# A change to a kernel

A Trainium2 kernel in Tile for eight cores. Each change is traced through the code before it is run; then its result is given, and at the end why.

## The inputs

From the reference program:

~~~python
D_MODEL = 2048
BATCH = 1
SEQ = 512
DEPTH = 1
CHUNK = 64
EPS = 1e-6
A_HEADS = 8
A_HEAD_DIM = 128
A_WIDTH = A_HEADS * A_HEAD_DIM
B_HEADS = 8
B_HEAD_DIM = 128
B_WIDTH = B_HEADS * B_HEAD_DIM
Q_RANK = 512
KV_RANK = 256
IDX_HEADS = 16
IDX_DIM = 128
TOPK_MAX = 256
Q_BLOCK = 128
REL_BUCKETS = 32
REL_MAX_DIST = 128
SPLIT_SIZES = (A_WIDTH, A_WIDTH, A_WIDTH, A_WIDTH,
               Q_RANK, KV_RANK, IDX_DIM, IDX_HEADS, B_WIDTH,
               D_MODEL, D_MODEL)
SPLIT_POINTS = tuple(sum(SPLIT_SIZES[:i + 1]) for i in range(len(SPLIT_SIZES) - 1))
IN_WIDTH = sum(SPLIT_SIZES)
kernel_name = 'hgrn2_dsa_gated_hybrid_block'
F32 = jnp.float32
_drawn_inputs = setup_float32
def setup_float32(seed: int = 0) -> dict:
    key = jax.random.key(0)
    ks = jax.random.split(key, 20)
    nrm = lambda k, shape, scale: jax.random.normal(k, shape, F32) * scale
    return {
        'x': nrm(ks[0], (BATCH, SEQ, D_MODEL), 1.0),
        'norm_w': 1.0 + nrm(ks[1], (DEPTH, D_MODEL), 0.02),
        'w_in': nrm(ks[2], (DEPTH, D_MODEL, IN_WIDTH), D_MODEL ** -0.5),
        'lb_table': nrm(ks[3], (DEPTH + 1, A_WIDTH), 0.1),
        'gnorm_a': 1.0 + nrm(ks[4], (DEPTH, A_HEAD_DIM), 0.02),
        'q_norm_w': 1.0 + nrm(ks[5], (DEPTH, Q_RANK), 0.02),
        'kv_norm_w': 1.0 + nrm(ks[6], (DEPTH, KV_RANK), 0.02),
        'w_uq': nrm(ks[7], (DEPTH, Q_RANK, B_WIDTH), Q_RANK ** -0.5),
        'w_qidx': nrm(ks[8], (DEPTH, Q_RANK, IDX_HEADS * IDX_DIM), Q_RANK ** -0.5),
        'w_ukv': nrm(ks[9], (DEPTH, KV_RANK, 2 * B_WIDTH), KV_RANK ** -0.5),
        'kidx_norm_w': 1.0 + nrm(ks[10], (DEPTH, IDX_DIM), 0.02),
        'kidx_norm_b': nrm(ks[11], (DEPTH, IDX_DIM), 0.02),
        'w_pa': nrm(ks[12], (DEPTH, A_WIDTH, D_MODEL), A_WIDTH ** -0.5),
        'w_pb': nrm(ks[13], (DEPTH, B_WIDTH, D_MODEL), B_WIDTH ** -0.5),
        'w_out': nrm(ks[14], (DEPTH, D_MODEL, D_MODEL), D_MODEL ** -0.5),
        'rel_bias': nrm(ks[15], (REL_BUCKETS, B_HEADS), 0.5),
        'final_norm_w': 1.0 + nrm(ks[16], (D_MODEL,), 0.02),
    }
def setup_float32(seed=0):
    import zlib
    import numpy as np
    out = dict(_drawn_inputs(seed))
    spreads = {}
    factors = {'norm_w': 4.827,
     'lb_table': 8.0,
     'gnorm_a': 8.0,
     'q_norm_w': 8.0,
     'kv_norm_w': 8.0,
     'kidx_norm_w': 8.0,
     'kidx_norm_b': 8.0,
     'rel_bias': 3.052,
     'final_norm_w': 2.902}
    for name, (base, spread) in spreads.items():
        noise = np.random.default_rng([zlib.crc32(name.encode()), seed]).standard_normal(out[name].shape)
        drawn = base * np.exp(spread * noise) if base else spread * noise
        out[name] = __import__('jax').numpy.asarray(drawn.astype(out[name].dtype))
    for name, factor in factors.items():
        out[name] = (out[name] * factor).astype(out[name].dtype)
    return out
def setup_inputs():
    return {k: jnp.asarray(v).astype(jnp.bfloat16) for k, v in setup_float32(0).items()}
~~~

## The kernel

This version passes the check below. Parts that the changes do not touch are left out, as marked.

~~~python
import math
import numpy as np
import ml_dtypes
from concourse import mybir, bass
from concourse.libnrt import PhysicalAddress, get_dma_mask_from_physical, logical_to_physical_core_id
F32 = mybir.dt.float32
F32R = mybir.dt.float32r
BF = mybir.dt.bfloat16
I32 = mybir.dt.int32
U16 = mybir.dt.uint16
ALU = mybir.AluOpType
ACT = mybir.ActivationFunctionType
# ... lines 13 to 61 left out
def kernel(tc, ins, outs):
# ... lines 63 to 75 left out
    def at(t, fn):
        plan.append((t, len(plan), fn))
    with tc.sbuf_pool(name="wp", bufs=12) as wp, tc.sbuf_pool(name="cst", bufs=1) as cst, \
# ... lines 79 to 125 left out
        wc = []
        L = {}
        def load_main(off, nm):
            t = W([128, 16, 128], nm)
            load(t[:], w_in[0, :, bass.ds(pid * 128 + off, 128)].rearrange("(k p) f -> p k f", p=128))
            L[nm] = t
        def load_m(off, nm, hs=(0, 1)):
            L.setdefault(nm, [])
            for hf in hs:
                t = W([128, 8, 256], f"{nm}{hf}")
                L["last"] = load(t[:], w_in[0, 1024 * hf:1024 * (hf + 1), bass.ds(pid * 256 + off, 256)].rearrange("(k p) f -> p k f", p=128))
                L[nm].append(t)
        def load_wc(i):
# ... lines 139 to 146 stand in the diff
                for lo, n, src in VROWS[1:]:
                    if lo >= 25:
                        src = src[bass.ds(pid * 128, 128)]
                    nc.sync.dma_start(out=vrow[lo:lo + n, :], in_=src.rearrange("(k p) -> k p", p=128))
        nw = cst.tile([128, 16], F32, name="nw")
        vf = cst.tile([128, 11], F32, name="vf")
        nhalf = cst.tile([128, 4], F32, name="nhalf")
        V.memset(nhalf[:], -0.5)
        sdiv = cst.tile([64, 3], F32, name="sdiv")
        V.memset(sdiv[:, 0:1], 1.0 / 512)
        V.memset(sdiv[:, 1:2], 1.0 / 256)
        V.memset(sdiv[:, 2:3], 1.0 / 128)
# ... lines 159 to 170 stand in the diff
                L["wqi"].append(t)
            load_main(0, "w_q")
            pen2 = cst.tile([128, 256], F32, name="pen2")
            inv = cst.tile([128, 512], BF, name="inv")
            for hf in range(2):
                nc.sync.dma_start(out=pen2[64 * hf:64 * hf + 64, :], in_=d_pen[bass.ds(pid, 1), 256 * hf:256 * hf + 256].to_broadcast([64, 256]))
            nc.sync.dma_start(out=inv[:], in_=d_inv[bass.ds(pid, 1), :].to_broadcast([128, 512]))
            L["pen2"], L["inv"] = pen2, inv
            oneh = cst.tile([32, 576], BF, name="oneh")
            nc.sync.dma_start(out=oneh[:], in_=d_onehot[bass.ds(pid, 1), :, :].rearrange("o b u -> (o b) u"))
            rb = cst.tile([32, 8], BF, name="rb")
            nc.sync.dma_start(out=rb[:], in_=ins["rel_bias"][:, :])
            L["oneh"], L["rb"] = oneh, rb
            masks = cst.tile([128, 6, 32], U16, name="masks")
            nc.sync.dma_start(out=masks[:], in_=d_mask[:, :, :])
            L["masks"] = masks
            L["wukv"] = []
            for k in range(2):
                t = cst.tile([128, 2048], BF, name=f"wukv{k}")
                load(t[:], ins["w_ukv"][0, 128 * k:128 * (k + 1), :])
                L["wukv"].append(t)
            L["wuq"] = []
            for k in range(2):
                t = W([128, 2, 1024], f"wuq{k}")
                load(t[:], ins["w_uq"][0, 256 * k:256 * (k + 1), :].rearrange("(k p) f -> p k f", p=128))
                L["wuq"].append(t)
# ... lines 197 to 205 stand in the diff
                L[nm] = t
        def loads5():
            L["wo"] = []
            for k in range(2):
                t = W([128, 8, 256], f"wo{k}")
                load(t[:], ins["w_out"][0, 1024 * k:1024 * (k + 1), :].rearrange("(k p) f -> p k f", p=128))
                L["wo"].append(t)
            xc = sb.tile([128, 4, 256], BF, name="xc")
            nc.sync.dma_start(out=xc[:], in_=ins["x"][0, :, bass.ds(pid * 256, 256)].rearrange("(b p) f -> p b f", p=128))
            fnw = cst.tile([128, 256], BF, name="fnw")
            nc.sync.dma_start(out=fnw[:], in_=ins["final_norm_w"][:].partition_broadcast(128))
            L["xc"], L["fnw"] = xc, fnw
        def rsqrt(o, v, P, n):
            G.tensor_tensor(out=o, in0=v, in1=nhalf[0:P, 0:n], op=ALU.pow)
        with tc.collective(replica_groups=ALL8, shared_outs=[kall[:], ckall[:], hTh[0][:], hTh[1][:], yy[:], bgT[:], mah[0][:], mah[1][:], zsall[0][:], zsall[1][:]], sems=13) as cc:
# ... lines 221 to 226 left out
            HL = sb.tile([128, 16, 2, 64], BF, name="HL", tag="T4b")
# ... lines 228 to 256 left out
            S.copy(HL[:, 8:16, 0, :], xw[:, 8:16, :])
            for hf in range(2):
                ks = slice(8 * hf, 8 * hf + 8)
                hl_op = V.tensor_tensor(out=HL[:, ks, 1, :], in0=xw[:, ks, :], in1=HL[:, ks, 0, :], op=ALU.subtract)
                if hf == 0:
                    L["hT_trig"] = hl_op.ins
            em = sb.tile([64, 1], F32, name="em")
            V.tensor_scalar(out=em[:], in0=mse[:], scalar1=EPS, scalar2=None, op0=ALU.mult)
            c1 = bank(pb, "c1")
            c2 = bank(pb, "c2")
            def cmm(k):
                l = HL[:, k, :, :]
# ... lines 269 to 275 stand in the diff
            V.tensor_copy(vf[:], vp[:, 16:27])
            V.tensor_scalar(out=vf[:, 8:9], in0=vf[:, 8:9], scalar1=0.5, scalar2=None, op0=ALU.mult)
            V.tensor_tensor(out=lbd[:, 0:1], in0=vf[:, 9:10], in1=vf[:, 10:11], op=ALU.subtract)
            S.activation(out=lbd[:, 1:2], in_=lbd[:, 0:1], func=ACT.Sigmoid)
            S.activation(out=lbd[:, 2:3], in_=lbd[:, 0:1], func=ACT.Sigmoid, scale=-1.0)
            loads2()
            sma = L["sma"] = sb.tile([128, 2, 512], F32, name="sma", tag="T4a")
            aps = [bank(pm, f"sma{j}") for j in range(2)]
            def ma_mm(j, k0, k1):
                for k in range(k0, k1):
                    T.matmul(aps[j][:], L["w_ma"][k // 8][:, k % 8, 128 * j:128 * j + 128], hTv[k // 8][:, :, k % 8, :], start=(k == 0), stop=(k == 15))
                if k1 == 16:
# ... lines 288 to 304 stand in the diff
                    def go():
                        if i == 0:
                            st["ps"] = bank(pm, nm)
                        for k in range(16 * i // n, 16 * (i + 1) // n):
                            T.matmul(st["ps"][:], wget(k), hTv[k // 8][:, :, k % 8, :], start=(k == 0), stop=(k == 15))
                        if i == n - 1:
                            post(st["ps"])
                    return go
                for i in range(n):
                    at(t0 + dt * i, step(i))
            def m_gate(t0, nm, dst, wn, dts=(0.53, 0.53)):
                def post(j):
                    def go(ps):
                        if j == 0 and nm not in L:
                            L[nm] = sb.tile([128, 2, 512], F32, name=nm, tag=dst)
                        S.activation(out=L[nm][:, j, :], in_=ps[:], func=ACT.Tanh, scale=0.5)
                    return go
                for j in range(2):
                    main_T(t0[j], nm, lambda k, j=j: L[wn][k // 8][:, k % 8, 128 * j:128 * j + 128], post(j), dt=dts[j])
# ... lines 324 to 336 left out
            def cnorm():
# ... lines 338 to 355 left out
            def ctransk():
# ... lines 357 to 363 left out
                bcast(0, kall[:], khl[:].rearrange("p a t -> p (a t)"))
                L["tk"] = tk
            def ctransq():
                tk = L["tk"]
                tq = bank(pt, "tq")
                for k in range(4):
                    T.transpose(tq[:, 64 * k:64 * k + 64], c_sb[:, 128 * k:128 * k + 128], ident[0:64, 0:64])
                V.tensor_tensor(out=cq32[:], in0=tq[:, 0:256].rearrange("p (a t) -> p a t", a=4), in1=vf[:, 0:4].unsqueeze(2).to_broadcast([128, 4, 64]), op=ALU.mult)
                V.tensor_copy(cqh[:, 0], cq32[:])
                V.tensor_tensor(out=cqh[:, 1], in0=cq32[:], in1=cqh[:, 0], op=ALU.subtract)
                V.tensor_tensor(out=ck[:], in0=tk[:, 64:192].rearrange("p (a t) -> p a t", a=2), in1=vf[:, 4:6].unsqueeze(2).to_broadcast([128, 2, 64]), op=ALU.mult)
                bcast(1, ckall[:], ck[:].rearrange("p a t -> p (a t)"))
# ... lines 376 to 384 stand in the diff
                        L["qi"] = sb.tile([128, 2, 16, 64], BF, name="qi", tag="T4e")
                    qi = L["qi"]
                    ps = bank(pb, f"qi{qd}")
                    for h in range(4):
                        n = 0
                        for k in range(4):
                            for a in range(2):
                                T.matmul(ps[:, 64 * h:64 * h + 64], L["wqi"][qd][:, k, 128 * h:128 * h + 128], cqh[:, a, k, :], start=(n == 0), stop=(n == 7))
                                n += 1
                    psv = ps[:, 0:256].rearrange("p (h t) -> p h t", h=4)
                    S.copy(qi[:, 0, 4 * qd:4 * qd + 4, :], psv)
                    V.tensor_tensor(out=qi[:, 1, 4 * qd:4 * qd + 4, :], in0=psv, in1=qi[:, 0, 4 * qd:4 * qd + 4, :], op=ALU.subtract)
                return go
            def score(i):
                def go():
                    qi = L["qi"]
                    ps = bank(pb, f"sc{i}")
                    for n, (a, b) in enumerate(((0, 0), (0, 1), (1, 0))):
                        T.matmul(ps[:], qi[:, a, 2 * i:2 * i + 2, :], kav[:, :, b, :], start=(n == 0), stop=(n == 2))
                    if i == 0:
                        L["acc"] = sb.tile([128, 512], F32, name="acc", tag="T2a")
                    acc = L["acc"]
                    if i == 0:
                        V.tensor_scalar(out=acc[:], in0=ps[:], scalar1=0.0, scalar2=wsel[:, i:i + 1], op0=ALU.max, op1=ALU.mult)
                    else:
                        rl = rot.tile([128, 512], F32, name="rl", tag="r2k", bufs=2)
# ... lines 411 to 420 stand in the diff
            oth = sb.tile([128, 128], F32, name="oth")
            thr = sb.tile([128, 1], F32, name="thr")
            selm = sb.tile([128, 512], BF, name="selm")
            def foldf():
                ps = bank(pb, "fold")
                T.matmul(ps[:], fold, L["acc"][:], start=True, stop=True)
                L["fold"] = ps
                V.tensor_tensor(out=sk[0:64, :], in0=ps[0:64, 0:256], in1=L["pen2"][0:64, :], op=ALU.add)
                V.tensor_tensor(out=sk[64:128, :], in0=ps[64:128, 256:512], in1=L["pen2"][64:128, :], op=ALU.add)
            def rnd(it):
                def go():
                    cur = sk if it == 0 else wk
                    V.max(m8[:, 8 * it:8 * it + 8], cur[:])
                    if it < 15:
                        V.match_replace(wk[:], m8[:, 8 * it:8 * it + 8], cur[:], 2 * NEG)
                return go
            def thresh():
                V.tensor_copy(oth[0:64, :], m8[64:128, :])
                V.tensor_copy(oth[64:128, :], m8[0:64, :])
                rev = bass.AP(oth[:].tensor, oth[:].offset + 127, [list(oth[:].ap[0]), [-1, 128]])
# ... lines 441 to 448 stand in the diff
            TE = TK + RD * 16
            TA = TE + 1.2
            at(TE, thresh)
            cum = sb.tile([128, 512], F32, name="cum")
            kA = sb.tile([128, 512], BF, name="kA", tag="mt0")
            qA = sb.tile([128, 512], BF, name="qA", tag="mt1")
            vA = sb.tile([128, 4, 128], BF, name="vA")
            A256 = sb.tile([128, 2, 256], BF, name="A256")
            A128 = sb.tile([128, 2, 128], BF, name="A128")
            Ad = sb.tile([128, 4, 128], BF, name="Ad")
            def post_f(ps):
                sg = sb.tile([128, 512], F32, name="sg", tag="a2", bufs=2)
                S.activation(out=sg[:], in_=ps[:], func=ACT.Sigmoid)
                L["sg"] = sg
            def post_f2():
                f = sb.tile([128, 512], F32, name="f", tag="a2", bufs=2)
                V.tensor_scalar(out=f[:], in0=L["sg"][:], scalar1=lbd[:, 2:3], scalar2=lbd[:, 1:2], op0=ALU.mult, op1=ALU.add)
                lf = sb.tile([128, 512], F32, name="lf", tag="a2", bufs=2)
                S.activation(out=lf[:], in_=f[:], func=ACT.Ln)
                S.activation(out=lbd[:, 3:4], in_=lbd[:, 0:1], func=ACT.Tanh)
                L["f"], L["lf"] = f, lf
            def post_f3():
                V.tensor_scalar(out=kA[:], in0=L["f"][:], scalar1=-1.0, scalar2=1.0, op0=ALU.mult, op1=ALU.add)
# ... lines 472 to 485 stand in the diff
                        L["vps"] = bank(pm, "m_i")
                    vps = L["vps"]
                    for k in range(16):
                        for a in range(2):
                            T.matmul(vps[64 * a:64 * a + 64, 128 * b:128 * b + 128], hTv[k // 8][:, 2 * b + a, k % 8, :], L["w_i"][:, k, :], start=(k == 0), stop=(k == 15))
                    if b == 3:
# ... lines 492 to 498 stand in the diff
                    bp = bank(pt, f"bp{a}")
                    T.matmul(bp[0:8, 0:n], L["rb"][:], L["oneh"][:, lo:lo + n], start=True, stop=True)
                    S.copy(bv[:, lo:lo + n], bp[0:8, 0:n])
                d_bv = dr.tile([8, 576], BF, name="d_bv")
                nc.sync.dma_start(out=d_bv[:], in_=bv[:])
                L["d_bv"] = d_bv
            def bias2():
                d_bv = L["d_bv"]
                bias = sb.tile([128, 4, 512], BF, name="bias", tag="T4e")
                for h in range(8):
                    src = d_bv[:]
# ... lines 510 to 517 stand in the diff
                for h in range(8):
                    n = 0
                    for k in range(4):
                        for a in range(2):
                            T.matmul(ps[:, 64 * h:64 * h + 64], L["wuq"][k // 2][:, k % 2, h * 128:(h + 1) * 128], cqh[:, a, k, :], start=(n == 0), stop=(n == 7))
                            n += 1
                psv = ps[:].rearrange("p (h t) -> p h t", h=8)
                S.copy(qt[:, 0], psv)
# ... lines 526 to 533 stand in the diff
                        L["wkT"] = sb.tile([128, 8, 256], BF, name="wkT", tag="T4c")
                    wukv = L["wukv"]
                    tp = pt.tile([128, 4, 256], BF, name="tp", tag="t")
                    for hh in range(4):
                        h = 4 * h2 + hh
                        for c in range(2):
# ... lines 540 to 547 stand in the diff
            def qcf(c):
                def go():
                    ps = bank(pb, f"qc{c}")
                    for h in range(8):
                        for a in range(2):
# ... lines 553 to 571 stand in the diff
                    ps = bank(pb, f"lg{i}")
                    for c in range(2):
                        T.matmul(ps[:], qc[:, c, 2 * i:2 * i + 2, :], ckv[:, :, c, :], start=(c == 0), stop=False)
                    T.matmul(ps[:], flip, L["bias"][:, i, :], start=False, stop=False)
# ... lines 576 to 582 stand in the diff
                    T.matmul(lg[i][:], negi, selm[:], start=False, stop=True)
                return go
            def mx_(i):
                def go():
                    ps = lg[i]
                    mx = rot.tile([128, 1], F32, name="mx", tag="mx", bufs=4)
                    V.reduce_max(out=mx[:], in_=ps[:], axis=AX.X, negate=True)
                    P = rot.tile([128, 512], BF, name="P", tag="r1k", bufs=4)
                    sm = rot.tile([128, 1], F32, name="sm", tag="sm", bufs=4)
                    S.activation(out=P[:], in_=ps[:], func=ACT.Exp, bias=mx[:], accum_out=sm[:])
                    L[f"P{i}"] = (P, sm)
                return go
            def pt_(i):
# ... lines 596 to 623 left out
                    for h in (2 * i, 2 * i + 1):
                        for c in range(2):
                            T.matmul(yo[:, 64 * h:64 * h + 64], L["wukv"][c][:, 256 * h + 128:256 * h + 256], pc[:, c, 64 * h:64 * h + 64], start=(c == 0), stop=(c == 1))
                return go
            for i in range(4):
                at(TA + 0.01 * i, mask_(i))
                at(TA + (0.1, 0.8, 1.5, 2.1)[i], mx_(i))
                at(TA + (2.0, 2.7, 3.4, 4.1)[i], pt_(i))
                at(TA + (3.4, 4.2, 5.0, 5.8)[i], pcf(i))
                at(TA + (4.0, 4.8, 5.6, 6.4)[i], yof(i))
            def ybf():
                yb = sb.tile([128, 512], BF, name="yb")
                V.tensor_tensor(out=yb[:], in0=L["yo"][:], in1=bgT[:].rearrange("p r t -> p (r t)"), op=ALU.mult)
# ... lines 637 to 645 stand in the diff
                th = rot.tile([128, 512], F32, name="th", tag="Db", bufs=4)
                S.activation(out=th[:], in_=ps[:], func=ACT.Tanh, scale=0.5)
                V.scalar_tensor_tensor(out=ga[:], in0=th[:], scalar=1.0, in1=ps[:], op0=ALU.add, op1=ALU.mult)
            def post_b(ps):
                th = rot.tile([128, 512], F32, name="th", tag="Db", bufs=4)
                S.activation(out=th[:], in_=ps[:], func=ACT.Tanh, scale=0.5)
                L["bth"] = (th, ps)
            def post_b2():
# ... lines 654 to 663 stand in the diff
                    cv = cum[:].rearrange("p (b two h) -> p b two h", two=2, h=h)
                    ref = cv[:, :, 0, h - 1:h].to_broadcast([128, nb, h])
                    D = rot.tile([128, nb, 2, h], F32, name="D", tag="Db", bufs=4)
                    G.tensor_tensor(out=D[:, :, 0, :], in0=ref, in1=cv[:, :, 0, :], op=ALU.subtract)
                    G.tensor_tensor(out=D[:, :, 1, :], in0=cv[:, :, 1, :], in1=ref, op=ALU.subtract)
                    L[f"D{h}"] = D
                return go
            def lev_e(li, h):
                def go():
                    D = L[f"D{h}"]
                    E = rot.tile([128, 256 // h, 2, h], BF, name="E", tag="E", bufs=9)
                    S.activation(out=E[:].rearrange("p b two h -> p (b two h)"), in_=D[:].rearrange("p b two h -> p (b two h)"), func=ACT.Exp)
                    L[f"E{h}"] = E
                return go
            def lev_m(li, h):
                def go():
                    E = L[f"E{h}"]
                    Gt = rot.tile([128, 512], BF, name="Gt", tag="Gt", bufs=4)
                    Gv = Gt[:].rearrange("p (b two h) -> p b two h", two=2, h=h)
                    kv_ = kA[:].rearrange("p (b two h) -> p b two h", two=2, h=h)
                    qv_ = qA[:].rearrange("p (b two h) -> p b two h", two=2, h=h)
                    G.tensor_tensor(out=Gv[:, :, 0, :], in0=kv_[:, :, 0, :], in1=E[:, :, 0, :], op=ALU.mult)
                    G.tensor_tensor(out=Gv[:, :, 1, :], in0=qv_[:, :, 1, :], in1=E[:, :, 1, :], op=ALU.mult)
                    L[f"Gt{h}"] = Gt
                return go
            def lev_p(li, h):
                def go():
                    Gt = L[f"Gt{h}"]
                    if h in (256, 64, 128, 4):
                        L["lvb"] = bank(pt, f"lv{h}")
                    ps = L["lvb"]
                    if h == 256:
                        for b in range(2):
                            T.matmul(ps[:, 256 * b:256 * b + 256], Gt[:, 128 * b:128 * b + 128], Gt[:, 256:512], start=True, stop=True)
                        S.copy(A256[:], ps[:].rearrange("p (b f) -> p b f", b=2))
                    elif h == 64:
                        for b in range(4):
                            T.matmul(ps[0:64, 128 * b + 64:128 * b + 128], Gt[:, 128 * b:128 * b + 64], Gt[:, 128 * b + 64:128 * b + 128], start=True, stop=True)
                    elif h == 32:
                        for b in range(4):
                            for a in range(2):
                                c0 = 128 * b + 64 * a
                                T.matmul(ps[64 * a:64 * a + 32, c0 + 32:c0 + 64], Gt[:, c0:c0 + 32], Gt[:, c0 + 32:c0 + 64], start=True, stop=True)
                        pv = ps[:].rearrange("p (b f) -> p b f", b=4)
                        S.copy(Ad[0:64, :, 64:128], pv[0:64, :, 64:128])
                        for a in range(2):
                            S.copy(Ad[64 * a:64 * a + 32, :, 64 * a + 32:64 * a + 64], pv[64 * a:64 * a + 32, :, 64 * a + 32:64 * a + 64])
                    elif h == 128:
                        for b in range(2):
                            T.matmul(ps[:, 128 * b:128 * b + 128], Gt[:, 256 * b:256 * b + 128], Gt[:, 256 * b + 128:256 * b + 256], start=True, stop=True)
                    else:
                        compact(ps, {16: 256, 8: 384, 4: 0, 2: 128, 1: 256}[h], Gt, Gt)
                        if h == 8:
                            S.copy(A128[:], ps[:, 0:256].rearrange("p (b f) -> p b f", b=2))
                            L["lvx"] = ps
                        if h == 1:
                            compact(ps, 384, kA, qA)
                            L["lvy"] = ps
                return go
            def compact(ps, c0, l, r):
                for b in range(4):
                    for q in range(4):
                        o = 128 * b + 32 * q
                        T.matmul(ps[32 * q:32 * q + 32, c0 + 32 * b:c0 + 32 * b + 32], l[:, o:o + 32], r[:, o:o + 32], start=True, stop=True,
                                 tile_position=(0, 32 * q))
            Ac = L["Ac"] = sb.tile([128, 4, 32], BF, name="Ac")
            def cpred(l, ps, c0):
                V.copy_predicated(Ac[:], L["masks"][:, l, :].unsqueeze(1).to_broadcast([128, 4, 32]), ps[:, c0:c0 + 128].rearrange("p (b f) -> p b f", b=4))
            def lev_cx():
                cpred(0, L["lvx"], 256)
                cpred(1, L["lvx"], 384)
            def lev_cy():
                for l, c0 in ((2, 0), (3, 128), (4, 256), (5, 384)):
                    cpred(l, L["lvy"], c0)
# ... lines 738 to 747 stand in the diff
                ops = bank(pt, "ops")
                for b in range(4):
                    terms = [(Ad[:, b, :], b)]
                    if b == 1:
                        terms.append((A128[:, 0, :], 0))
                    if b == 3:
                        terms.append((A128[:, 1, :], 2))
                    if b >= 2:
                        terms += [(A256[:, s_, 128 * (b - 2):128 * (b - 1)], s_) for s_ in range(2)]
                    for n, (l, s_) in enumerate(terms):
                        T.matmul(ops[:, 128 * b:128 * b + 128], l, vA[:, s_, :], start=(n == 0), stop=(n == len(terms) - 1))
                L["ops"] = ops
            def obr2():
# ... lines 761 to 764 left out
                    S.activation(out=sqo[:], in_=ops[:, 128 * b:128 * b + 128], func=ACT.Square, accum_out=so[:, b:b + 1])
                V.tensor_scalar(out=so[:], in0=so[:], scalar1=1.0 / 128, scalar2=EPS * 512, op0=ALU.mult, op1=ALU.add)
                ro = sb.tile([128, 4], F32, name="ro")
                rsqrt(ro[:], so[:], 128, 4)
                on = sb.tile([128, 4, 128], BF, name="on")
                V.tensor_tensor(out=on[:], in0=ops[:].rearrange("p (b f) -> p b f", b=4), in1=ro[:].unsqueeze(2).to_broadcast([128, 4, 128]), op=ALU.mult)
                L["on"] = on
            def yaf():
                tp = pt.tile([128, 4, 128], BF, name="otp", tag="t")
                for b in range(4):
                    T.transpose(tp[:, b, :], L["on"][:, b, :], identb)
                ya = sb.tile([128, 512], BF, name="ya")
                V.scalar_tensor_tensor(out=ya[:], in0=tp[:].rearrange("p b f -> p (b f)"), scalar=vf[:, 8:9], in1=L["ga"][:], op0=ALU.mult, op1=ALU.mult)
# ... lines 778 to 784 stand in the diff
            at(TY + 1, mtf)
            def paf(h):
                def go():
                    ps = bank(pm, "pa")
                    for j in range(2):
                        for k in range(8):
                            T.matmul(ps[:, 256 * j:256 * j + 256], L["w_pa"][:, k, 128 * j:128 * j + 128], yaall[:, k, 256 * h:256 * h + 256], start=(k == 0), stop=(k == 7))
                    hs = slice(256 * h, 256 * h + 256)
                    t1 = rot.tile([128, 2, 256], F32, name="t1", tag="Db", bufs=4)
                    V.scalar_tensor_tensor(out=t1[:], in0=L["sma"][:, :, hs], scalar=1.0, in1=ps[:].rearrange("p (j t) -> p j t", j=2), op0=ALU.add, op1=ALU.mult)
                    t1s[h] = t1
                return go
            def pbf(h):
                def go():
                    ybv = yball.rearrange("p r (h t) -> p r h t", h=8)
                    ps = bank(pm, "pbm")
                    for j in range(2):
                        for k in range(8):
                            T.matmul(ps[:, 256 * j:256 * j + 256], L["w_pb"][:, k, 128 * j:128 * j + 128], ybv[:, 4 * h:4 * h + 4, k, :], start=(k == 0), stop=(k == 7))
                    hs = slice(256 * h, 256 * h + 256)
                    t2 = rot.tile([128, 2, 256], F32, name="t2", tag="Db", bufs=4)
                    mt = sb.tile([128, 2, 256], BF, name=f"mt{h}", tag=f"mt{h}")
                    V.scalar_tensor_tensor(out=t2[:], in0=L["smb"][:, :, hs], scalar=1.0, in1=ps[:].rearrange("p (j t) -> p j t", j=2), op0=ALU.add, op1=ALU.mult)
# ... lines 808 to 814 stand in the diff
            at(TP + 6.3, pbf(1))
            plan.sort(key=lambda p: (p[0], p[1]))
            for _, _, fn in plan:
                fn()
            z = sb.tile([128, 4, 256], F32, name="z", tag="T4e")
            fin = sb.tile([128, 2, 2, 256], BF, name="fin", tag="T4c")
            wo, xc, fnw = L["wo"], L["xc"], L["fnw"]
            zs = [sb.tile([128, 2], F32, name=f"zs{h}") for h in range(2)]
            zr = [sb.tile([128, 2], F32, name=f"zr{h}") for h in range(2)]
            def warm(n):
                wps = bank(pt, "warm")
                for _ in range(n):
                    T.matmul(wps[:], identb, yball[:, 0, :], start=True, stop=True)
            def outp(h, mid=None):
                mav = mah[h][:].rearrange("p r (j t) -> p r j t", j=2)
                for b in range(2):
                    bb = 2 * h + b
                    ps = bank(pb, f"z{bb}")
                    for k in range(16):
                        T.matmul(ps[:, 0:256], mav[:, k // 2, k % 2, 128 * b:128 * b + 128], wo[k // 8][:, k % 8, :], start=(k == 0), stop=(k == 15))
                    V.scalar_tensor_tensor(out=z[:, bb, :], in0=ps[:, 0:256], scalar=0.5, in1=xc[:, bb, :], op0=ALU.mult, op1=ALU.add)
                    zq = rot.tile([128, 256], BF, name="zq", tag="zq", bufs=2)
                    S.activation(out=zq[:], in_=z[:, bb, :], func=ACT.Square, accum_out=zs[h][:, b:b + 1])
                    if b == 0 and mid:
                        mid()
                bcast(8 + h, zsall[h][:], zs[h][:])
            def norm(h):
                V.tensor_reduce(out=zr[h][:], in_=zsall[h][:].rearrange("p r b -> p b r"), axis=AX.X, op=ALU.add)
                V.tensor_scalar(out=zr[h][:], in0=zr[h][:], scalar1=1.0 / 2048, scalar2=EPS, op0=ALU.mult, op1=ALU.add)
                rsqrt(zr[h][:], zr[h][:], 128, 2)
# ... lines 845 to 847 left out
            def send(h):
                for arm in tc.SwitchCoreId([mybir.EngineType.Pool, mybir.EngineType.SP], n=ARMS):
                    rank = arm.logical % 8
                    dst = logical_to_physical_core_id((arm.logical - rank) % 128, arm.node_id_4 & 1, trn_type="TRN2")
                    free = get_dma_mask_from_physical(arm.pa.phys, dst)
                    mask = sum(1 << e for e in [e for e in range(16) if free >> e & 1][:NE])
                    pa = PhysicalAddress.from_phys(dst, node_id=arm.node_id_4)
                    cc.remote_dma(fa[:, h, rank, :], fin[:, h].rearrange("p b f -> p (b f)"), remote_sem=cc.sems[10 + h],
                                  pid=pa.pnc, routing_id=pa.rid, dma_engine_mask=mask)
                    if rank == 0:
                        cc.wait_inc(cc.sems[10 + h], 8 * NE, acquire=[fa[:, h]])
                        for b in range(2):
# ... lines 860 to 868 stand in the diff
~~~

## The check

Each version is built for the chip and then run in the instruction-level simulator with its race detector on. The run must end, and the outputs must be finite and agree with the reference within bounds. A version can fail by a data race, a semaphore race, a deadlock, NaN or inf, wrong values, a read of memory that it has not written, or a refusal by the build. The simulator fills memory that was never written with NaN and refuses most reads of bytes that still belong to an earlier tile. Tile gives a tile its slot at its first write; tiles of one tag take their slots in the order in which the code first writes them, while other ready work may be reordered; a deadlock over slots is found when the kernel is built. The race detector takes semaphore waits and drains, with what follows from them, as order. Queue order serves between TensorE's matmuls and transposes, except in the row-tile case below; on another engine it does not order a compute instruction's write after an earlier compute instruction's read, whatever the distance. It also counts as data races, when nothing orders them, two engines on one PSUM bank and 32-partition quadrant, reads included; two matmuls from different row tiles of one tiling mode into one bank and quadrant; and two Pool instructions in which different Q7 cores both read or both write the same 16 partitions, the cores being counted from each operand's start partition. A wait on an engine's compute instruction covers its earlier compute instructions. Most reads of SBUF or PSUM bytes last written under another tensor's name are refused, padding included.

## Change 1, to the kernel above

~~~diff
--- before.py
+++ after.py
@@ -139,8 +139,8 @@
             t = W([128, 2, 912], f"wc{i}")
             load(t[:], w_in[0, 256 * i:256 * (i + 1), 4096:5008].rearrange("(k p) f -> p k f", p=128))
             wc.append(t)
-        for i in range(4):
-            if i == 3:
+        for i in range(3):
+            if i == 2:
                 load_m(6032, "w_ma", (0,))
             load_wc(i)
             if i == 2:
@@ -159,12 +159,14 @@
         one1 = cst.tile([128, 1], F32, name="one1")
         V.memset(one1[:], 1.0)
         def loads2():
-            L["wqi"] = []
             load_m(6032, "w_ma", (1,))
             tc.add_manual_dep(L["last"].ins, L["hT_trig"].name, mybir.DependencyInfo(mybir.DependencyClass.Sync, mybir.DependencyReason.DATA), reason="send first")
-            for i in range(4, 8):
+            for i in range(3, 8):
                 load_wc(i)
+            load_m(8080, "w_mb")
+        def loads2b():
             load_main(1024, "w_f")
+            L["wqi"] = []
             for k in range(4):
                 t = W([128, 4, 512], f"wqi{k}")
                 load(t[:], ins["w_qidx"][0, :, 512 * k:512 * k + 512].rearrange("(k p) f -> p k f", p=128))
@@ -197,9 +199,8 @@
             load_main(2048, "w_i")
         def loads3():
             load_main(3072, "w_g")
+        def loads4():
             load_main(5008, "w_b")
-        def loads4():
-            load_m(8080, "w_mb")
             for nm in ("w_pa", "w_pb"):
                 t = W([128, 8, 256], nm)
                 load(t[:], ins[nm][0].rearrange("(k p) f -> p k f", p=128))
@@ -269,7 +270,7 @@
                 w = wc[k // 2]
                 T.matmul(c1[:], l, w[:, k % 2, 0:512], start=(k == 0), stop=(k == 15))
                 T.matmul(c2[:, 0:400], l, w[:, k % 2, 512:912], start=(k == 0), stop=(k == 15))
-            for k in range(6):
+            for k in range(4):
                 cmm(k)
             vp = pt.tile([128, 32], BF, name="vp", tag="t")
             T.transpose(vp[:, 0:27], vrow[0:27, :], identb[0:27, 0:27])
@@ -288,17 +289,18 @@
                     S.activation(out=sma[:, j, :], in_=aps[j][:], func=ACT.Tanh, scale=0.5)
             ma_mm(0, 0, 8)
             ma_mm(1, 0, 8)
+            cmm(4)
+            cmm(5)
+            ma_mm(0, 8, 16)
             cmm(6)
             cmm(7)
-            ma_mm(0, 8, 16)
+            ma_mm(1, 8, 12)
             cmm(8)
             cmm(9)
-            ma_mm(1, 8, 12)
-            cmm(10)
-            cmm(11)
             ma_mm(1, 12, 16)
-            for k in range(12, 16):
+            for k in range(10, 16):
                 cmm(k)
+            loads2b()
             def main_T(t0, nm, wget, post, n=8, dt=0.53):
                 st = {}
                 def step(i):
@@ -376,9 +378,9 @@
                 wiv = c_sb[:, 896:912].rearrange("p (i two) -> p i two", two=2)
                 S.copy(wsel[0:64, :], wiv[:, :, 0])
                 S.copy(wsel[64:128, :], wiv[:, :, 1])
-            at(39.7, cnorm)
-            at(44.6, ctransk)
-            at(45.2, ctransq)
+            at(35.0, cnorm)
+            at(39.5, ctransk)
+            at(40.1, ctransq)
             def qidx(qd):
                 def go():
                     if qd == 0:
@@ -411,10 +413,10 @@
                         S.activation(out=rl[:], in_=ps[:], func=ACT.Relu)
                         V.scalar_tensor_tensor(out=acc[:], in0=rl[:], scalar=wsel[:, i:i + 1], in1=acc[:], op0=ALU.mult, op1=ALU.add)
                 return go
-            for qd, t in enumerate((46.9, 48.3, 49.7, 51.1)):
+            for qd, t in enumerate((41.2, 42.6, 44.0, 45.4)):
                 at(t, qidx(qd))
             for i in range(8):
-                at(52.7 + 0.8 * i, score(i))
+                at(46.6 + 0.8 * i, score(i))
             sk = sb.tile([128, 256], F32, name="sk")
             wk = sb.tile([128, 256], F32, name="wk")
             m8 = sb.tile([128, 128], F32, name="m8")
@@ -441,8 +443,8 @@
                 V.tensor_tensor(out=m8[:], in0=m8[:], in1=rev, op=ALU.max)
                 V.tensor_reduce(out=thr[:], in_=m8[:], axis=AX.X, op=ALU.min)
                 V.scalar_tensor_tensor(out=selm[:], in0=L["fold"][:], scalar=thr[:], in1=L["inv"][:], op0=ALU.is_lt, op1=ALU.max)
-            at(59.6, foldf)
-            TK = 60.6
+            at(53.6, foldf)
+            TK = 54.6
             RD = 0.97
             for it in range(16):
                 at(TK + RD * it, rnd(it))
@@ -472,14 +474,14 @@
                 V.tensor_tensor_scan(out=cum[:], data0=one1[:].to_broadcast([128, 512]), data1=L["lf"][:], initial=0.0, op0=ALU.mult, op1=ALU.add)
                 G.memset(Ad[:], 0.0)
                 G.memset(L["Ac"][:], 0.0)
-            at(46.5, post_f2)
-            at(48.0, post_f3)
+            at(46.9, post_f2)
+            at(48.5, post_f3)
             def post_q(ps):
                 th = rot.tile([128, 512], F32, name="th", tag="Db", bufs=4)
                 S.activation(out=th[:], in_=ps[:], func=ACT.Tanh, scale=0.5)
                 V.scalar_tensor_tensor(out=qA[:], in0=th[:], scalar=1.0, in1=ps[:], op0=ALU.add, op1=ALU.mult)
-            main_T(40.4, "m_f", lambda k: L["w_f"][:, k, :], post_f)
-            main_T(58.5, "m_q", lambda k: L["w_q"][:, k, :], post_q)
+            main_T(40.3, "m_f", lambda k: L["w_f"][:, k, :], post_f, dt=0.75)
+            main_T(52.4, "m_q", lambda k: L["w_q"][:, k, :], post_q)
             def val(b):
                 def go():
                     if b == 0:
@@ -492,7 +494,7 @@
                         S.copy(vA[:], vps[:].rearrange("p (b f) -> p b f", b=4))
                 return go
             for b in range(4):
-                at((64.5, 66.1, 67.3, 71.5)[b], val(b))
+                at((62.3, 63.6, 66.5, 67.7)[b], val(b))
             def bias1():
                 bv = sb.tile([8, 576], BF, name="bv")
                 for a, (lo, n) in enumerate(((0, 512), (512, 64))):
@@ -510,8 +512,8 @@
                     tap = bass.AP(src.tensor, src.offset + h * 576, [[1, 64], [1, 512]])
                     nc.sync.dma_start(out=bias[64 * (h % 2):64 * (h % 2) + 64, h // 2, :], in_=tap)
                 L["bias"] = bias
-            at(51.0, bias1)
-            at(54.0, bias2)
+            at(46.2, bias1)
+            at(52.0, bias2)
             def qproj():
                 qt = sb.tile([128, 2, 8, 64], BF, name="qt", tag="T2b")
                 ps = bank(pb, "qps")
@@ -526,8 +528,8 @@
                 L["qt"], L["psq"] = qt, psv
             def qsub():
                 V.tensor_tensor(out=L["qt"][:, 1], in0=L["psq"], in1=L["qt"][:, 0], op=ALU.subtract)
-            at(62.7, qproj)
-            at(65.2, qsub)
+            at(56.7, qproj)
+            at(59.2, qsub)
             def wkt(h2):
                 def go():
                     if h2 == 0:
@@ -540,8 +542,8 @@
                             T.transpose(tp[:, hh, 128 * c:128 * c + 128], wukv[c][:, 256 * h:256 * h + 128], identb)
                     S.copy(L["wkT"][:, 4 * h2:4 * h2 + 4, :], tp[:])
                 return go
-            at(65.6, wkt(0))
-            at(67.2, wkt(1))
+            at(58.6, wkt(0))
+            at(60.2, wkt(1))
             qc = sb.tile([128, 2, 8, 64], F32R, name="qc")
             ckb = sb.tile([128, 2, 8, 64], BF, name="ckb")
             ckt = sb.tile([128, 4, 256], BF, name="ckt")
@@ -553,19 +555,19 @@
                             T.matmul(ps[:, 64 * h:64 * h + 64], L["wkT"][:, h, 128 * c:128 * c + 128], L["qt"][:, a, h, :], start=(a == 0), stop=(a == 1))
                     S.mul(qc[:, c], ps[:].rearrange("p (h t) -> p h t", h=8), 128 ** -0.5)
                 return go
-            at(68.9, qcf(0))
-            at(69.4, qcf(1))
+            at(62.9, qcf(0))
+            at(63.4, qcf(1))
             def ckbf():
                 for c in range(2):
                     G.tensor_copy(ckb[:, c], ckv[:, :, c, :].bitcast(F32))
-            at(62.5, ckbf)
+            at(58.6, ckbf)
             def cktf():
                 for c in range(2):
                     tp = pt.tile([128, 4, 128], BF, name="ctp", tag="t")
                     for b in range(4):
                         T.transpose(tp[:, b, :], ckb[:, c, 2 * b:2 * b + 2, :], identb)
                     S.copy(ckt[:, :, 128 * c:128 * c + 128], tp[:])
-            at(68.4, cktf)
+            at(61.4, cktf)
             lg = [None] * 4
             def logit(i):
                 def go():
@@ -576,7 +578,7 @@
                     lg[i] = ps
                 return go
             for i in range(3):
-                at(70.0 + 0.85 * i, logit(i))
+                at(64.0 + 0.85 * i, logit(i))
             at(TA + 0.025, logit(3))
             def mask_(i):
                 def go():
@@ -637,9 +639,9 @@
                 bcast(5, yball, yb[:])
             TY = TA + 6.5
             at(TY, ybf)
-            at(53.0, loads3)
-            at(61.8, loads4)
-            at(62.5, loads5)
+            at(51.0, loads3)
+            at(63.0, loads4)
+            at(64.5, loads5)
             bg = sb.tile([128, 8, 64], BF, name="bg")
             def post_g(ps):
                 ga = L["ga"] = sb.tile([128, 512], F32, name="ga", tag="a2", bufs=2)
@@ -654,10 +656,10 @@
                 th, ps = L["bth"]
                 V.scalar_tensor_tensor(out=bg[:].rearrange("p r t -> p (r t)"), in0=th[:], scalar=1.0, in1=ps[:], op0=ALU.add, op1=ALU.mult)
                 bcast(3, bgT[:], bg[:], "R p S f -> S p R f", a2a=True)
-            m_gate((87.4, 92.0), "smb", "T4b", "w_mb")
-            main_T(82.0, "m_g", lambda k: L["w_g"][:, k, :], post_g, dt=0.6)
+            m_gate((35.2, 58.3), "smb", "T4b", "w_mb")
+            main_T(75.8, "m_g", lambda k: L["w_g"][:, k, :], post_g, dt=0.6)
             at(TA + 4.7, post_b2)
-            main_T(76.6, "m_b", lambda k: L["w_b"][:, k, :], post_b, dt=0.6)
+            main_T(70.4, "m_b", lambda k: L["w_b"][:, k, :], post_b, dt=0.6)
             def lev_d(li, h):
                 def go():
                     nb = 256 // h
@@ -738,10 +740,10 @@
                 for q in range(4):
                     G.tensor_copy(Ad[32 * q:32 * q + 32, :, 32 * q:32 * q + 32], Ac[32 * q:32 * q + 32, :, :])
             for li, h in enumerate((256, 64, 32, 128, 16, 8, 4, 2, 1)):
-                at(52.0 + 1.22 * li, lev_d(li, h))
-                at(55.5 + 1.22 * li, lev_e(li, h))
-                at(65.0 + 1.27 * li, lev_m(li, h))
-                at(66.6 + 1.27 * li, lev_p(li, h))
+                at(49.0 + 1.22 * li, lev_d(li, h))
+                at(51.8 + 1.22 * li, lev_e(li, h))
+                at(59.7 + 1.27 * li, lev_m(li, h))
+                at(60.8 + 1.27 * li, lev_p(li, h))
             at(TE + 0.85, lev_cx)
             at(TE + 0.9, lev_cy)
             def obr():
@@ -778,7 +780,7 @@
                 bcast(4, yaall, ya[:])
             at(TA + 3.0, obr)
             at(TA + 6.0, obr2)
-            at(88.2, yaf)
+            at(82.2, yaf)
             t1s = {}
             def mtf():
                 L["mt"] = sb.tile([128, 8, 2, 64], BF, name="mt", tag="T2b")
@@ -808,7 +810,7 @@
                     V.tensor_tensor(out=mt[:], in0=t1s[h][:], in1=t2[:], op=ALU.add)
                     bcast(6 + h, mah[h][:], mt[:].rearrange("p j t -> p (j t)"))
                 return go
-            TP = 96.5
+            TP = 88.0
             at(TP, paf(0))
             at(TP + 2.1, pbf(0))
             at(TP + 4.2, paf(1))
@@ -860,9 +862,10 @@
                             nc.sync.dma_start(out=out[0, 256 * h + 128 * b:256 * h + 128 * b + 128, :].rearrange("p (r f) -> p r f", r=8),
                                               in_=fa[:, h, :, 256 * b:256 * b + 256])
             outp(0)
-            outp(1, lambda: norm(0))
+            norm(0)
             fins(0)
             send(0)
+            outp(1)
             norm(1)
             fins(1)
             send(1)
~~~

### Trace

**Step 1. Hunks in order.**
- First loads: `range(3)`; order wc0, wc1, `w_ma0`, wc2 in the `W` pool of 12 slots; the `if i == 2` vrow block stays.
- `loads2`/`loads2b`: wc3 to wc7 and both `w_mb` halves in the first; `w_f`, `wqi`, `w_q`, pen2, masks, `wukv`, `wuq`, `w_i` in the second.
- `w_b` moves from `loads3` to `loads4`; `w_mb` leaves `loads4`.
- `cmm` goes 0-3, then 4-15 between the `ma_mm` parts; `loads2b()` follows.
- Plan times move, mostly by -6. The first `smb` gate goes to 35.2 (tag T4b, a pm bank), the second to 58.3.
- `lev_d/e/m/p`, `val`, `bias1/2`, `wkt`, `cktf`, `loads3..5` and `TP` move too.
- Tail: `norm(0)`, `fins(0)`, `send(0)` now precede `outp(1)`.

**Step 2. Does `cmm` still cover all k with loaded weights?** The calls are 0..3, (4,5), (6,7), (8,9), then `range(10, 16)`: sixteen, once each, k=0 starting and k=15 stopping. `wc[k // 2]` for k=3 is wc1, for k=4 wc2; both are first loads. k=6 reads wc3, appended by `loads2()`, which is called before `ma_mm(0, 0, 8)`. `ma_mm` covers (0: 0-8, 8-16) and (1: 0-8, 8-12, 12-16). Nothing is missing.

**Step 3. Can the 12 `W` slots deadlock?** Through `loads2` the printed tiles are wc0, wc1, w_ma0, wc2, w_ma1, wc3 to wc7, w_mb0, w_mb1: exactly 12, no release needed. `loads2b` is called after every `cmm` and `ma_mm` has been traced, so 10 of the 12 are freed by TensorE instructions already in program order. It asks for w_f, four wqi, w_q, two wuq and w_i: 9, with w_mb 11 live. `loads3` at 51.0 adds w_g. By then w_f (40.3 + 7·0.75 = 45.55) and wqi (45.4) are finished. `loads4` at 63.0 takes three and `loads5` at 64.5 two; w_mb ended at 58.3 + 3.71 = 62.01, w_q at 56.11, wuq at 56.7. No load waits for a reader that needs that load.

**Step 4. Does `L["last"]` still name the right load?** `add_manual_dep(L["last"].ins, ...)` stands directly after `load_m(6032, "w_ma", (1,))`; the `w_mb` call that overwrites it comes later in the function. The edge keeps its target.

**Step 5. Is anything from `loads2b` read before it is written?** Between `loads2()` and `loads2b()` only `ma_mm` and `cmm` stand, which read w_ma, wc, hTv and HL. rb and oneh are first read by `bias1` at 46.2, pen2 by `foldf`, masks by `lev_cx`: all plan entries, run after the loads. `w_b` comes at 63.0 and is read from 70.4.

**Step 6. T4b: can `smb` take its slot at 38.91?** The earlier printed holder is `HL`, whose `cmm` readers are all traced before the plan runs, so `smb` waits only for earlier work. It then lives until `pbf(1)`. A further T4b tile between 38.91 and the end would wait on `smb`; the printed T4 tags are sma (a), HL and smb (b), wkT and fin (c), qi, bias and z (e). Lines 324-355 and 596-623 are left out, so a tag there stays unseen. `m_gate` creates the tile at j=0 and reuses `L["smb"]` for j=1, so both halves are written before `pbf`.

**Step 7. PSUM pool pm.** In order, of the printed ones up to m_g: sma0 and sma1; smb0 35.2 to 38.91; m_f 40.3 to 45.55; m_q 52.4 to 56.11; smb1 58.3 to 62.01; m_i 62.3 to 67.7; m_b 70.4 to `post_b2`; m_g 75.8 to 80.0. TE = 54.6 + 15.52 = 70.12 and TA = 71.32, so `post_b2` is at 76.02 and, of the tiles listed after sma, only m_b and m_g overlap. sma already holds two banks at once, so two suffice for the tiles listed.

**Step 8. PSUM pools pt and pb.** The `lev_p` times are 60.8 (256), 62.07 (64), 63.34 (32), 64.61 (128), up to 68.42 (4) and 70.96 (1). The 128 bank is held to `lev_cx` at 70.97, the 4 bank to `lev_cy` at 71.02. The 0.01 margin still puts `L["lvy"]`, set at 70.96, before its reader. `cktf` at 61.4 falls between the first two lev banks, and `wkt` at 58.6 and 60.2 before them; no third pt tile opens between 68.42 and 70.97. `obr` is at 74.32. In pb, fold lives from 53.6 to 70.12, qps from 56.7 to 59.2, then qc0 and qc1, lg0 to lg2 from 64.0, and lg3 only at 71.345: at most four.

**Step 9. Rotating tags and producers.** Db has 4 slots: D0 to D2 open at 49.0, 50.22 and 51.44, E0 at 51.8 closes the first, D3 follows at 52.66, so three are live. `post_q` at 56.11 adds one to D4 and D5. Gt: 59.7 to 60.8, gap 1.1 under the pitch 1.27, one live. `cum` is made at 48.5 before `lev_d` at 49.0; qA at 56.11 before `lev_m` at 59.7; the last E at 61.56 before its `lev_m` at 69.86. qt's low half at 59.2 precedes `qcf` at 62.9; ckb at 58.6 precedes `cktf`. `ga` is ready at 80.0, `yaf` at 82.2.

**Step 10. `bias` in T4e.** `bias2` at 52.0 is traced before `score(7)` at 52.2, the last reader of `qi`. Could the bias DMAs block it? They wait on the release of `qi`; the scores take qi, kav and wsel, none from a later SP load, so TensorE reaches score 7 and frees the slot. Fewer scores now lie behind it than before.

**Step 11. Tail: can rank 0 hang in `send(0)`?** Its arm waits for `8 * NE` on `cc.sems[10]`, with Pool and SP held. Every other core's `send(0)` needs `zsall[0]`, which needs core 0's `bcast(8, ...)`, issued in `outp(0)` and itself upstream of core 0's `norm(0)`. Nothing there needs `bcast(9)` from `outp(1)`, now after the wait. `mah[1]` is sent by `pbf(1)`, earlier. The circle does not close.

**Step 12. Tail: races.** `fins(0)` takes `fin[:, 0]` and z blocks 0 and 1, while `outp(1)` writes z blocks 2 and 3 and `zs[1]`. Semaphores 8, 9, 10 and 11 are separate, within `sems=13`. Peers write `fa[:, 0]` only after core 0's `zs[0]`, behind core 0's `outp(0)` matmuls; per the Trainium skill's TensorE page matmuls complete in program order, so that covers core 0's earlier matmul reads. Where `fa` lies is left out; the data dependence of `send(0)` is what it was before.

**Step 13. Weighing.** No printed line gives a fault. The riskiest new access is the early `smb` write in T4b, closed on the printed lines by `HL`'s readers all being traced before the plan; next is `send(0)` before `outp(1)`, closed by `bcast(8)` lying upstream of it. The remaining doubt is a slot deadlock through an unseen T4b tile. The forecast is a pass.

Verdict before the run: it passes the check (chance of passing: 77 in 100).

### Result

The version passed the check.

## Why change 1 passed

A near version read memory that it had not written, or went out of bounds:

~~~text
concourse.bass_interp.WorkerFailure: Worker process crashed during simulation: 1 (exit code 1), 2 (exit code 1), 3 (exit code 1), 4 (exit code 1), 5 (exit code 1), 6 (exit code 1), 7 (exit code 1), 8 (exit code 1)
Worker 1 raised RuntimeError: Attempt to read data for sbuf tensor cum_367 (id: 84) accessed memory that's uninitialized
(The other workers' errors are in this exception's `raised`, and on stderr.)
~~~

From that version to this one:

~~~diff
--- before.py
+++ after.py
@@ -741,6 +741,6 @@
                     G.tensor_copy(Ad[32 * q:32 * q + 32, :, 32 * q:32 * q + 32], Ac[32 * q:32 * q + 32, :, :])
             for li, h in enumerate((256, 64, 32, 128, 16, 8, 4, 2, 1)):
-                at(47.5 + 1.22 * li, lev_d(li, h))
-                at(50.5 + 1.22 * li, lev_e(li, h))
+                at(49.0 + 1.22 * li, lev_d(li, h))
+                at(51.8 + 1.22 * li, lev_e(li, h))
                 at(59.7 + 1.27 * li, lev_m(li, h))
                 at(60.8 + 1.27 * li, lev_p(li, h))
~~~

The place that could most easily have broken is the order of two plan entries around `cum`. `post_f3` fills it through `V.tensor_tensor_scan(out=cum[:], ...)`, and `lev_d` reads it through `cv = cum[:].rearrange(...)`.

The numbers in `at` are only sort keys: `plan.sort(key=lambda p: (p[0], p[1]))` fixes the order in which the closures are traced. A read traced before the write has no producer to depend on. The trace order comes from the code, and the message fits a read without a producer.

Change 1 moves the writer later, from `at(48.0, post_f3)` to `at(48.5, post_f3)`, and the reader earlier, from 52.0 to `at(49.0 + 1.22 * li, lev_d(li, h))`. The chain holds: `m_f` ends at 40.3 + 7·0.75 = 45.55, `post_f2` is at 46.9, `post_f3` at 48.5, and the first `lev_d` at 49.0. The margin shrinks from 4.0 to 0.5.

The near version had `at(47.5 + 1.22 * li, lev_d(li, h))`. Its first trip, h = 256, was traced at 47.5, before 48.5; the second, at 48.72, came after. The message names `cum_367` as "uninitialized", so that first trip is the early reader. The later `lev_e` time only follows its `D`. The passing kernel before the change was protected by 48.0 against 52.0.

On a chip. No chip run of this version is shown, and a pass in the simulator leaves that open.

The trace in hindsight. The forecast was right. Step 9 decided it: "`cum` is made at 48.5 before `lev_d` at 49.0". Step 13 nevertheless ranked the `smb` write and `send(0)` as riskier.

Step 11 is false in "waits for `8 * NE` on `cc.sems[10]`, with Pool and SP held": `cc.wait_inc` only declares the count and holds no engine; the later reads of `fa[:, h]` named in `acquire` wait. The absence of a circle still stands.

Step 8 is false in "The 0.01 margin still puts `L["lvy"]`, set at 70.96, before its reader": that reader is `lev_cy` at 71.02, a margin of 0.06; `lev_cx` at 70.97 reads `lvx`, set at 67.15.

Step 1 is loose in "then 4-15 between the `ma_mm` parts": only `cmm` 4 to 9 stand between them, and 10 to 15 follow the last part, `ma_mm(1, 12, 16)`. Step 2 has the calls right.

Steps 6 and 12 rested partly on left-out lines. The pass settles the T4b doubt: the build found no slot deadlock.

To carry over. When times in a sorted trace plan are moved, compare the first trip of each reader with the time of the entry that writes its buffer; here the first `lev_d` entry, h = 256, must sort after `post_f3`.
